# A change to a kernel

A Trainium2 kernel in Tile for eight cores. Each change is traced through the code before it is run; then its result is given, and at the end why.

## The inputs

From the reference program:

~~~python
D_MODEL = 2048
BATCH = 1
SEQ = 256
DEPTH = 1
GLA_HEADS = 4
GLA_DK = D_MODEL // 16
GLA_DV = D_MODEL // 8
GLA_GATE_RANK = 16
GLA_GATE_TAU = 16.0
GLA_CHUNK = 64
CONV_WIDTH = 4
NSA_HEADS = 8
NSA_KV_HEADS = 2
NSA_GROUP = NSA_HEADS // NSA_KV_HEADS
NSA_HEAD_DIM = 128
CMP_BLOCK = 32
CMP_STRIDE = 16
CMP_HIDDEN = 128
SEL_BLOCK = 64
SEL_TOPK = 16
WINDOW = 512
Q_BLOCK = 128
D_FF = -(-8 * D_MODEL // (3 * 256)) * 256
EPS = 1e-6
NEG = -1e30
GLA_QK = GLA_HEADS * GLA_DK
GLA_VW = GLA_HEADS * GLA_DV
GLA_QKV = 2 * GLA_QK + GLA_VW
NSA_QW = NSA_HEADS * NSA_HEAD_DIM
NSA_KVW = NSA_KV_HEADS * NSA_HEAD_DIM
MIX_WIDTH = GLA_VW + NSA_QW
PROJ_SIZES = (GLA_QKV, GLA_GATE_RANK, GLA_VW, NSA_QW, NSA_KVW, NSA_KVW, NSA_KVW, NSA_KVW, NSA_KVW, NSA_KVW, 3 * NSA_HEADS)
PROJ_WIDTH = sum(PROJ_SIZES)
kernel_name = 'hybrid_gla_nsa_block'
_drawn_inputs = setup_float32
def setup_float32(seed: int = 0) -> dict:
    key = jax.random.key(0)
    ks = jax.random.split(key, 22)
    def dense(k, shape, fan_in):
        return jax.random.normal(k, shape, jnp.float32) * fan_in ** -0.5
    def gain(k, d):
        return 1.0 + 0.02 * jax.random.normal(k, (DEPTH, d), jnp.float32)
    dh = NSA_HEAD_DIM
    return {
        'x': jax.random.normal(ks[0], (BATCH, SEQ, D_MODEL), jnp.float32),
        'attn_norm_g': gain(ks[1], D_MODEL),
        'w_in': dense(ks[2], (DEPTH, D_MODEL, PROJ_WIDTH), D_MODEL),
        'gla_conv_w': dense(ks[3], (DEPTH, CONV_WIDTH, GLA_QKV), CONV_WIDTH),
        'gla_gate_w2': dense(ks[4], (DEPTH, GLA_GATE_RANK, GLA_QK), GLA_GATE_RANK),
        'gla_gate_b': 0.02 * jax.random.normal(ks[5], (DEPTH, GLA_QK), jnp.float32),
        'gla_norm_g': gain(ks[6], GLA_DV),
        'nsa_q_norm_g': gain(ks[7], dh),
        'nsa_kc_norm_g': gain(ks[8], dh),
        'nsa_ks_norm_g': gain(ks[9], dh),
        'nsa_kw_norm_g': gain(ks[10], dh),
        'cmp_k_pos': 0.1 * jax.random.normal(ks[11], (DEPTH, CMP_BLOCK, dh), jnp.float32),
        'cmp_k_w1': dense(ks[12], (DEPTH, CMP_BLOCK * dh, CMP_HIDDEN), CMP_BLOCK * dh),
        'cmp_k_w2': dense(ks[13], (DEPTH, CMP_HIDDEN, dh), CMP_HIDDEN),
        'cmp_v_pos': 0.1 * jax.random.normal(ks[14], (DEPTH, CMP_BLOCK, dh), jnp.float32),
        'cmp_v_w1': dense(ks[15], (DEPTH, CMP_BLOCK * dh, CMP_HIDDEN), CMP_BLOCK * dh),
        'cmp_v_w2': dense(ks[16], (DEPTH, CMP_HIDDEN, dh), CMP_HIDDEN),
        'w_out': dense(ks[17], (DEPTH, MIX_WIDTH, D_MODEL), MIX_WIDTH),
        'ffn_norm_g': gain(ks[18], D_MODEL),
        'w_gate': dense(ks[19], (DEPTH, D_MODEL, D_FF), D_MODEL),
        'w_up': dense(ks[20], (DEPTH, D_MODEL, D_FF), D_MODEL),
        'w_down': dense(ks[21], (DEPTH, D_FF, D_MODEL), D_FF),
    }
def setup_float32(seed=0):
    import zlib
    import numpy as np
    out = dict(_drawn_inputs(seed))
    spreads = {}
    factors = {'attn_norm_g': 4.508,
     'gla_gate_w2': 4.034,
     'gla_gate_b': 187.674,
     'gla_norm_g': 6.426,
     'nsa_q_norm_g': 8.0,
     'nsa_kc_norm_g': 200.0,
     'nsa_ks_norm_g': 8.0,
     'nsa_kw_norm_g': 8.0,
     'cmp_k_pos': 8.0,
     'ffn_norm_g': 13.061,
     'cmp_v_pos': 8.0}
    for name, (base, spread) in spreads.items():
        noise = np.random.default_rng([zlib.crc32(name.encode()), seed]).standard_normal(out[name].shape)
        drawn = base * np.exp(spread * noise) if base else spread * noise
        out[name] = __import__('jax').numpy.asarray(drawn.astype(out[name].dtype))
    for name, factor in factors.items():
        out[name] = (out[name] * factor).astype(out[name].dtype)
    return out
def setup_inputs():
    return {k: jnp.asarray(v).astype(jnp.bfloat16) for k, v in setup_float32(0).items()}
~~~

## The kernel

This version passes the check below. Parts that the changes do not touch are left out, as marked.

~~~python
import concourse.bass as bass
from concourse import mybir
from concourse.masks import make_identity
F32 = mybir.dt.float32
F16 = mybir.dt.float16
BF = mybir.dt.bfloat16
A = mybir.ActivationFunctionType
OP = mybir.AluOpType
AX = mybir.AxisListType
ALL8 = ("core_a", "core_b", "hbm")
GROUPS = [list(range(8))]
EPS = 1e-6
NEG = -1e30
FF = 704
CHUNKS = ((0, 384), (384, 320))
def input_shard_spec():
    return {
        "w_out": (None, None, ALL8),
        "w_gate": (None, None, ALL8),
        "w_up": (None, None, ALL8),
        "w_down": (None, None, ALL8),
        "ffn_norm_g": (None, ALL8),
    }
def kernel(tc, ins, outs):
# ... lines 25 to 29 left out
    with (
        tc.tile_pool(name="sb", bufs=1) as sb,
        tc.tile_pool(name="wk", bufs=2) as wk,
# ... lines 33 to 35 left out
        tc.tile_pool(name="ps", bufs=8, space=bass.MemoryType.PSUM) as pp,
    ):
        ea = sb
        def bank(shape, dtype=F32, name="bk"):
            return pp.tile(shape, dtype, name=name, tag="bk")
        send_kv = sb.tile([128, 8, 256], F16, name="send_kv")
        recv_kv = sb.tile([128, 8, 256], F16, name="recv_kv")
        send_h = sb.tile([128, 30], F16, name="send_h")
        recv_h = sb.tile([128, 8, 30], F16, name="recv_h")
        send_d = sb.tile([128, 4], F32, name="send_d")
        recv_d = [sb.tile([128, 8, 4], F32, name=f"recv_d{i}") for i in range(5)]
        send_m = [sb.tile([128, 256], BF, name=f"send_m{i}") for i in range(2)]
        recv_m = [sb.tile([128, 8, 256], BF, name=f"recv_m{i}") for i in range(2)]
        send_g = [sb.tile([128, 128], F32, name=f"send_g{i}") for i in range(2)]
        recv_g = [sb.tile([128, 8, 128], F32, name=f"recv_g{i}") for i in range(2)]
        send_s = [sb.tile([128, 1], F32, name=f"send_s{i}") for i in range(2)]
        recv_s = [sb.tile([128, 8, 1], F32, name=f"recv_s{i}") for i in range(2)]
        send_f = [[sb.tile([128, 384], BF, name=f"send_f{i}{c}") for c in range(2)] for i in range(2)]
        recv_f = [[sb.tile([128, 8, 384], BF, name=f"recv_f{i}{c}") for c in range(2)] for i in range(2)]
        recv_n = [recv_f[i][0][:].rearrange("p r c -> p (r c)")[:, 0:2048].rearrange("p (r c) -> p r c", r=8) for i in range(2)]
        send_o = [sb.tile([128, 256], BF, name=f"send_o{i}") for i in range(2)]
        h32 = [sb.tile([128, 256], F32, name=f"h32{i}") for i in range(2)]
        rf = [sb.tile([128, 1], F32, name=f"rf{i}") for i in range(2)]
        rowT = sb.tile([128, 18], F32, name="rowT")
        wo = sb.tile([128, 16, 256], BF, name="wo")
        xm = sb.tile([128, 2, 256], BF, name="xm")
        wg = sb.tile([128, 16, FF], BF, name="wg")
        wu = sb.tile([128, 16, FF], BF, name="wu")
        id_bf = sb.tile([128, 128], BF, name="id_bf")
        id_f = sb.tile([128, 128], F32, name="id_f")
        ones_bf = sb.tile([128, 1], BF, name="ones_bf")
        hTs = [sb.tile([128, 2, 128], F32, name=f"hT{i}") for i in range(2)]
        sqhs = [sb.tile([128, 2, 128], BF, name=f"sqh{i}") for i in range(2)]
        mhalf = sb.tile([128, 4], F32, name="mhalf")
        recv_o = [wo[:].rearrange("p (i r) c -> p i r c", i=2)[:, i] for i in range(2)]
        recvs = [recv_kv, recv_h, *recv_d, *recv_m, *recv_g, *recv_s, *recv_f[0], *recv_f[1], wo]
        xt = ea.tile([128, 2, 2048], BF, name="xt")
# ... lines 73 to 75 left out
        rows = ea.tile([18, 128], BF, name="rows")
        nc.scalar.dma_start(out=rows[0:16, :], in_=ins["attn_norm_g"][0].rearrange("(k p) -> k p", p=128))
        nc.scalar.dma_start(out=rows[16:18, :], in_=ins["ffn_norm_g"][0].rearrange("(k p) -> k p", p=128))
        id_h = ea.tile([128, 128], F16, name="id_h")
        wz = ea.tile([128, 128], BF, name="wz")
        warm = ea.tile([128, 4], F32, name="warm")
        w = ea.tile([128, 16, 792], BF, name="w")
        wd = w[:].rearrange("p k n -> p (k n)")[:, 0:12288].rearrange("p (r m n) -> p r m n", r=8, m=6)
        nT = ea.tile([128, 16, 256], F16, name="nT")
        ssq = [ea.tile([128, 2], F32, name=f"ssq{i}") for i in range(2)]
        rstd = [ea.tile([128, 1], F32, name=f"rstd{i}") for i in range(2)]
        dg = [ea.tile([128, 128], F16, name=f"dg{i}") for i in range(2)]
# ... lines 88 to 91 left out
        SYNC = mybir.DependencyInfo(mybir.DependencyClass.Sync, mybir.DependencyReason.DATA)
        chain = []
        def track(d, *after):
            if len(chain) > 2:
                tc.add_manual_dep(d.ins, chain[-3].ins.name, SYNC, reason="bounded prefetch depth")
            for one in after:
                tc.add_manual_dep(d.ins, one.ins.name, SYNC, reason="the exchange goes first")
            chain.append(d)
        def load_ffn(c, qr, *after, which=(0, 1)):
            c0, n = CHUNKS[c]
            for dst, nm in [((wg, "w_gate"), (wu, "w_up"))[one] for one in which]:
                track(nc.sync.dma_start(
                    out=dst[:, qr * 4:qr * 4 + 4, c0:c0 + n],
                    in_=ins[nm][0][qr * 512:qr * 512 + 512, c0:c0 + n].rearrange("(k p) n -> p k n", p=128),
                ), *after)
        def load_part(c, k0, n_k, one, *after):
            c0, n = CHUNKS[c]
            dst, nm = ((wg, "w_gate"), (wu, "w_up"))[one]
            track(nc.sync.dma_start(
                out=dst[:, k0:k0 + n_k, c0:c0 + n],
                in_=ins[nm][0][k0 * 128:(k0 + n_k) * 128, c0:c0 + n].rearrange("(k p) n -> p k n", p=128),
            ), *after)
        def load_out(*after):
            track(nc.sync.dma_start(out=wo[:], in_=ins["w_out"][0].rearrange("(k p) n -> p k n", p=128)), *after)
            track(nc.sync.dma_start(out=xm[:], in_=x[:, bass.ds(pid * 256, 256)].rearrange("(i p) n -> p i n", p=128)))
        def keep_warm(n):
            pw = bank([128, 128])
            for _ in range(n):
                nc.tensor.matmul(pw[:], id_bf[:], id_bf[:], start=True, stop=True)
        def load_cols(dst0, n, src0):
            nc.sync.dma_start(
                out=w[:, :, dst0:dst0 + n],
                in_=w_in[:, src0].rearrange("(k p) n -> p k n", p=128),
            )
        def rsqrt_mean(dst, src, n):
            nc.vector.tensor_scalar(dst, src, 1.0 / n, EPS, OP.mult, OP.add)
            nc.gpsimd.tensor_tensor(dst, dst, mhalf[0:dst.shape[0], 0:dst.shape[1]], OP.pow)
        def prologue(warmups, early=None):
            nc.vector.memset(wz[:], 1.0)
            nc.vector.memset(mhalf[:], -0.5)
            nc.vector.memset(send_d[:], 0.0)
            nc.scalar.activation(warm[:], mhalf[:], A.Exp)
            make_identity(nc, id_bf[:])
            gather(s_d, recv_d[0], send_d)
            pw_ = bank([128, 128])
            for _ in range(warmups):
                nc.tensor.matmul(pw_[:], wz[:], wz[:], start=True, stop=True)
            nc.vector.memset(ones_bf[:], 1.0)
            for i in range(2):
                nc.vector.memset(send_f[i][1][64:128, 256:384], 0.0)
            if early is not None:
                early()
            nc.vector.tensor_copy(id_h[:], id_bf[:])
            pt = bank([128, 18], BF)
            nc.tensor.transpose(pt[:], rows[:], id_bf[0:18, 0:18])
            if warmups > 16:
                keep_warm(14)
            def square_sum(i, m):
                nc.scalar.activation(jka[:, 0:m], xt[:, i, 0:m], A.Square, scale=2048 ** -0.5, accum_out=ssq[i][:, 0:1])
                nc.vector.scalar_tensor_tensor(
                    jkb[:, 0:2048 - m], xt[:, i, m:2048], 1.0 / 2048, xt[:, i, m:2048], OP.mult, OP.mult,
                    accum_out=ssq[i][:, 1:2],
                )
            def inverse(i):
                nc.vector.scalar_tensor_tensor(rstd[i][:], ssq[i][:, 0:1], EPS, ssq[i][:, 1:2], OP.add, OP.add)
                nc.gpsimd.tensor_tensor(rstd[i][:], rstd[i][:], mhalf[:, 0:1], OP.pow)
# ... lines 158 to 162 left out
            nc.vector.tensor_copy(rowT[:], pt[:])
            nc.vector.tensor_copy(id_f[:], id_bf[:])
            for i in range(2):
                for kk in range(4):
                    pb = bank([128, 4, 128])
                    for a in range(4):
                        k = 4 * kk + a
                        nc.tensor.matmul(pb[:, a, :], xt[:, i, k * 128:(k + 1) * 128], dg[i][:], start=True, stop=True)
                    if kk % 2 == 0 or (i == 1 and kk == 3):
                        nc.vector.tensor_tensor(
# ... lines 173 to 178 left out
                        for a in range(4):
                            k = 4 * kk + a
                            nc.scalar.activation(nT[:, k, i * 128:(i + 1) * 128], pb[:, a, :], A.Copy, scale=rowT[:, k:k + 1])
        def proj_T(dst, c0, m):
            for k in range(16):
                nc.tensor.matmul(dst, w[:, k, c0:c0 + m], nT[:, k, :], start=k == 0, stop=k == 15)
        def proj(dst, i, c0, n):
            for k in range(16):
                nc.tensor.matmul(dst, nT[:, k, i * 128:(i + 1) * 128], w[:, k, c0:c0 + n], start=k == 0, stop=k == 15)
        with tc.collective(replica_groups=GROUPS, shared_outs=[r[:] for r in recvs], sems=17) as cc:
            s_d, s_kv, s_h, *s_all = cc.sems
            s_m, s_g, s_f, s_o, s_s, s_n = s_all[0:2], s_all[2:4], s_all[4:8], s_all[8:10], s_all[10:12], s_all[12:14]
            def gather(s, dst, src):
                dst, src = dst[:], src[:]
                n = cc.remote_dma_broadcast_einops(dst, src, remote_sem=s, repeat="R p f -> S p R f")
                cc.wait_inc(s, n, acquire=[dst])
            def send_on(s, dst, src):
                return cc.remote_dma_broadcast_einops(dst[:], src[:], remote_sem=s, repeat="R p f -> S p R f")
            def mixed_arrivals(i, n):
                cc.wait_inc(s_m[i], n, acquire=[recv_m[i][:], recv_d[3 + i][:]])
                cc.wait_inc(s_n[i], n, acquire=[recv_n[i][:], recv_d[3 + i][:]])
            def scatter(s, dst, src):
                dst, src = dst[:], src[:]
                n = cc.remote_dma_broadcast_einops(dst, src, remote_sem=s, rearrange="R P S F -> S P R F")
                cc.wait_inc(s, n, acquire=[dst])
            def nsa(kind):
                chain.clear()
                kv = "kv".index(kind)
                lo = 4 + 2 * kv
                j = nc.s_assert_within(pid, lo, lo + 1, skip_runtime_bounds_check_because="only cores lo and lo + 1 run this arm") - 4
                w1 = wg[:, :, 384:640]
                w2 = ea.tile([128, 128], BF, name="w2")
                rows3 = ea.tile([4, 128], BF, name="rows3")
                rowsp = ea.tile([16, 256], BF, name="rowsp")
                row3T = ea.tile([128, 4], F32, name="row3T")
                posT = ea.tile([128, 2, 16], F16, name="posT")
                qh = ea.tile([128, 2, 256], F16, name="qh")
                gate3 = ea.tile([128, 2, 6], F32, name="gate3")
                load_cols(0, 256, bass.ds(j * 256 + 4624, 256))
                load_cols(520, 128, bass.ds(j * 128 + 4112, 128))
                nc.sync.dma_start(out=rowsp[:], in_=ins[f"cmp_{kind}_pos"][0].rearrange("(g u) d -> g (u d)", u=2))
                for n, nm in enumerate(("nsa_q_norm_g", "nsa_kc_norm_g", "nsa_ks_norm_g", "nsa_kw_norm_g")):
                    nc.sync.dma_start(out=rows3[n:n + 1, :], in_=ins[nm][0:1, :])
                nc.sync.dma_start(out=w2[:], in_=ins[f"cmp_{kind}_w2"][0])
                load_cols(512, 6, bass.ds(j * 6 + 5648, 6))
                for half in range(2):
                    nc.sync.dma_start(
                        out=w[:, 8 * half:8 * half + 8, 256:512],
                        in_=w_in[1024 * half:1024 * half + 1024, bass.ds(j * 256 + 3088, 256)].rearrange("(k p) n -> p k n", p=128),
                    )
                nc.sync.dma_start(out=w1, in_=ins[f"cmp_{kind}_w1"][0].rearrange("(g p e) n -> p g (e n)", p=128, e=2))
                pw = ea.tile([128, 2, 2], F32, name="pw")
                perm = ea.tile([128, 2, 2, 128], F16, name="perm")
                def early():
                    nc.vector.memset(pw[:, 0, :], -0.5)
                    nc.vector.memset(pw[:, 1, :], 0.0)
                    nc.vector.memset(perm[:], 0.0)
                    nc.vector.memset(send_kv[:, 0:4, :], 0.0)
                prologue(32 if kv == 0 else 10, early)
                mcaus = ea.tile([128, 128], BF, name="mcaus")
# ... lines 239 to 242 left out
                mcmp = ea.tile([128, 2, 2, 15], BF, name="mcmp")
# ... lines 244 to 248 left out
                valid = ea.tile([128, 2], F32, name="valid")
# ... lines 250 to 256 left out
                gs = wk.tile([128, 3], F32, name="gs")
                rk = wk.tile([128, 2, 2], F32, name="rk")
                for i in range(2):
# ... lines 260 to 262 left out
                    if i == 1:
                        p3 = bank([128, 4], BF)
                        nc.tensor.transpose(p3[:], rows3[:], id_bf[0:4, 0:4])
                        ppos = bank([128, 2, 16], BF)
                        for e in range(2):
                            nc.tensor.transpose(ppos[:, e, :], rowsp[:, e::2], id_bf[0:16, 0:16])
                        nc.vector.tensor_copy(row3T[:], p3[:])
                        nc.vector.tensor_copy(posT[:], ppos[:])
                        nc.vector.tensor_scalar(gs[:], row3T[:, 1:4], row3T[:, 0:1], 128 ** -0.5, OP.mult, OP.mult)
                    for v in range(2):
                        kj = wk.tile([128, 128], F32, name="kj")
# ... lines 274 to 279 left out
                    )
                    kv_ready = nc.vector.tensor_tensor(
                        send_kv[:, 4:8, i * 128:(i + 1) * 128].rearrange("p (v two) d -> p v two d", two=2),
                        pk[:].rearrange("p (v d) -> p v d", v=2).unsqueeze(2).to_broadcast([128, 2, 2, 128]),
# ... lines 284 to 289 left out
                cT = ea.tile([128, 256], F16, name="cT")
# ... lines 291 to 293 left out
                ca = ea.tile([128, 2, 16, 15], F16, name="ca")
                def arrange():
                    pca = bank([128, 2, 256])
                    for e in range(2):
                        for u in range(2):
                            nc.tensor.matmul(pca[:, e, 0:255], perm[:, e, u, :], cT[:, u:u + 255], start=u == 0, stop=u == 1)
                    for e in range(2):
                        src = pca[:, e, :].rearrange("p (b g two) -> p g b two", g=8, two=2)[:, :, :, 0]
                        for half in range(2):
                            nc.vector.tensor_tensor(
                                ca[:, e, 8 * half:8 * half + 8, :], src[:, :, half:half + 15],
                                posT[:, e, 8 * half:8 * half + 8].unsqueeze(2).to_broadcast([128, 8, 15]), OP.add,
                            )
                ht = wk.tile([128, 15], F32, name="ht")
                hb = wk.tile([128, 15], F16, name="hb")
                zz = wk.tile([15, 128], F16, name="zz")
                dzz = wk.tile([15, 2, 15], F16, name="dzz")
                zj = wk.tile([15, 128], F32, name="zj")
                rc = wk.tile([15, 1], F32, name="rc")
                rq = [ea.tile([128, 2], F32, name=f"rq{i}") for i in range(2)]
                gt = wk.tile([128, 2, 6], F32, name="gt")
                qT = ea.tile([128, 2, 2, 128], F16, name="qT")
                kT = ea.tile([128, 2, 256], F16, name="kT")
                kvs = recv_kv[:, 4:8, :].rearrange("p s (i d) -> p s i d", i=2)
                pqs = [None, None]
                def gate_logits(i):
                    nc.scalar.activation(gt[:, i, :], pqs[i][:, 256:262], A.Tanh, scale=0.5)
                def turn_q(i, pqt):
                    for hh in range(2):
                        nc.tensor.transpose(pqt[:, hh, :], qh[:, i, hh * 128:(hh + 1) * 128], id_h[:])
                    nc.scalar.copy(qT[:, i], pqt[:])
# ... lines 325 to 329 left out
                for hh in range(2):
                    qj = wk.tile([128, 128], F32, name="qj")
# ... lines 332 to 340 left out
                )
                ph = bank([128, 15])
                pqt = [bank([128, 2, 128], F16) for _ in range(2)]
                pks = [bank([128, 256], F16) for _ in range(2)]
# ... lines 345 to 350 left out
                for hh in range(2):
                    qj = wk.tile([128, 128], F32, name="qj")
# ... lines 353 to 358 left out
                for n in range(32):
                    g, e = n // 2, n % 2
                    nc.tensor.matmul(ph[:], w1[:, g, e * 128:(e + 1) * 128], ca[:, e, g, :], start=n == 0, stop=n == 31)
                    if n == 19:
                        for a in range(2):
# ... lines 364 to 367 left out
                        for hh in range(2):
                            nc.tensor.transpose(pqt[1][:, hh, :], qh[:, 1, hh * 128:(hh + 1) * 128], id_h[:])
                nc.scalar.activation(ht[:], ph[:], A.Tanh, scale=0.5)
                nc.scalar.copy(qT[:, 1], pqt[1][:])
                nc.vector.scalar_tensor_tensor(hb[:], ht[:], 1.0, ph[:], OP.add, OP.mult)
                gate_logits(1)
                nc.gpsimd.tensor_scalar(gate3[:], gt[:], 0.5, 0.5, OP.mult, OP.add)
# ... lines 375 to 379 left out
                nms = [ea.tile([128, 2, 2], F32, name=f"nm{i}") for i in range(2)]
                sms = [ea.tile([128, 2, 2], F32, name=f"sm{i}") for i in range(2)]
                cfs = [ea.tile([128, 2, 2], F32, name=f"cf{i}") for i in range(2)]
                dcf = after_x[:, 0:1024].rearrange("p (u t) -> p u t", u=8)
                def top(i, hh):
                    nc.vector.tensor_reduce(nms[i][:, hh, :], pscs[i, hh][:], AX.X, OP.max, negate=True)
                    if i == 1:
                        nc.vector.tensor_tensor(
                            nms[1][:, hh, :], nms[1][:, hh, :], rq[1][:, hh:hh + 1].to_broadcast([128, 2]), OP.mult
                        )
                def exps(i, hh, parts=(0, 1)):
                    if parts[0] == 0:
                        prs[i, hh] = ea.tile([128, 2, 128 * (i + 1)], BF, name=f"pr{i}{hh}")
                    pr = prs[i, hh]
                    for a in parts:
                        nc.scalar.activation(
                            pr[:, a, :], pscs[i, hh][:, a, :], A.Exp, scale=rq[1][:, hh:hh + 1] if i == 1 else 1.0,
                            bias=nms[i][:, hh, a:a + 1], accum_out=sms[i][:, hh, a:a + 1],
                        )
                def scores(i, hh):
                    S = 128 * (i + 1)
                    ps_ = pscs[i, hh] = bank([128, 2, S])
                    for a in range(2):
                        nc.tensor.matmul(ps_[:, a, :], qT[:, i, hh, :], kT[:, a, 0:S], start=True, stop=False)
                        nc.tensor.matmul(ps_[:, a, S - 128:S], id_bf[:], mcaus[:], start=False, stop=True)
                def weights(i, done=False):
                    if not done:
                        nc.vector.reciprocal(cfs[i][:], sms[i][:])
                    nc.vector.tensor_tensor(
                        cfs[i][:], cfs[i][:], gate3[:, i, :].rearrange("p (h c) -> p h c", c=3)[:, :, 1:3], OP.mult
                    )
                def weigh(i, hh, on=nc.vector, parts=(0, 1)):
                    for a in parts:
                        on.tensor_scalar(dcf[:, 4 * i + 2 * hh + a, :], id_bf[:], cfs[i][:, hh, a:a + 1], None, OP.mult)
                poms = {}
                prTs = {}
                ppts = {}
                def spread(i, hh, copy):
                    prT = prTs[i, hh] = ea.tile([128, 2, 128 * (i + 1)], BF, name=f"prT{i}{hh}")
                    copy(prT[:], ppts[i, hh][:])
                def turn(i, hh, copy=None):
                    S = 128 * (i + 1)
                    ppt = ppts[i, hh] = bank([128, 2, S])
                    for a in range(2):
                        for t in range(i + 1):
                            nc.tensor.matmul(
                                ppt[:, a, t * 128:(t + 1) * 128], prs[i, hh][:, a, t * 128:(t + 1) * 128],
                                dcf[:, 4 * i + 2 * hh + a, :], start=True, stop=True,
                            )
                    if copy is not None:
                        spread(i, hh, copy)
                def values(i, hh):
                    po = poms[i, hh] = bank([128, 128])
                    for a in range(2):
                        for t in range(i + 1):
                            nc.tensor.matmul(
                                po[:], kvs[:, 2 * a + 1, t, :], prTs[i, hh][:, a, t * 128:(t + 1) * 128],
                                start=a == 0 and t == 0, stop=False,
                            )
                kcT = ea.tile([128, 15], F16, name="kcT")
                vcT = ea.tile([128, 15], F16, name="vcT")
                vc = ea.tile([15, 128], F16, name="vc")
                sc = [wk.tile([128, 2, 15], F32, name=f"sc{i}") for i in range(2)]
                sg = [wk.tile([128, 2, 15], F32, name=f"sgc{i}") for i in range(2)]
                mx4 = wk.tile([128, 4], F32, name="mx4")
                smc = [wk.tile([128, 2], F32, name=f"smc{i}") for i in range(2)]
                pcb = [wk.tile([128, 2, 15], BF, name=f"pcb{i}") for i in range(2)]
                def wide(ap):
                    return ap.unsqueeze(2).to_broadcast([128, 2, 15])
                def blend_sum(i):
                    nc.vector.tensor_reduce(smc[i][:], sc[i][:], AX.X, OP.add)
                    nc.gpsimd.tensor_tensor(sg[i][:], sc[i][:], wide(gate3[:, i, 0::3]), OP.mult)
                def blend(i):
                    nc.vector.tensor_tensor(pcb[i][:], sg[i][:], wide(smc[i][:]), OP.mult)
                pcT = wk.tile([15, 2, 2, 128], BF, name="pcT")
                ppcs = {}
                def turn_blocks(i, copy=nc.vector.tensor_copy):
                    ppc = ppcs[i] = bank([15, 2, 128], BF)
                    for hh in range(2):
                        nc.tensor.transpose(ppc[:, hh, :], pcb[i][:, hh, :], id_bf[:])
                    if copy is not None:
                        copy(pcT[:, i], ppc[:])
                def blocks(i):
                    for hh in range(2):
                        nc.tensor.matmul(poms[i, hh][:], vc[:], pcT[:, i, hh, :], start=False, stop=True)
                scores(0, 0)
                nc.tensor.matmul(pz[:], hb[:], w2[:], start=True, stop=True)
                scores(0, 1)
                scores(1, 0)
                pzt = bank([128, 2, 15])
                scores(1, 1)
                pwarm = bank([128, 128])
                def stay_warm(n):
                    for _ in range(n):
                        nc.tensor.matmul(pwarm[:], id_bf[:], id_bf[:], start=True, stop=True)
                def top_part(i, hh, a):
                    return nc.vector.tensor_reduce(nms[i][:, hh, a:a + 1], pscs[i, hh][:, a, :], AX.X, OP.max, negate=True)
                def top_scale(hh):
                    nc.vector.tensor_tensor(
                        nms[1][:, hh, :], nms[1][:, hh, :], rq[1][:, hh:hh + 1].to_broadcast([128, 2]), OP.mult
                    )
# ... lines 481 to 490 left out
                top_part(1, 0, 1)
                stay_warm(4)
                nc.tensor.matmul(pzt[:].rearrange("p n b -> p (n b)"), zz[:], dzz[:].rearrange("p n b -> p (n b)"), start=True, stop=True)
                h_ready = nc.vector.tensor_copy(send_h[:].rearrange("p (n b) -> p n b", n=2), pzt[:])
                gather(s_h, recv_h, send_h)
                stay_warm(21)
                top_scale(0)
                nc.vector.reciprocal(cfs[0][:], sms[0][:])
                top_part(1, 1, 0)
                exps(1, 0)
                weights(0, done=True)
                top_part(1, 1, 1)
                nc.vector.tensor_scalar(kcT[:], recv_h[:, kv + 4, 0:15], gs[:, 0:1], None, OP.mult)
# ... lines 504 to 509 left out
                for i, hh in units:
                    u = 2 * i + hh
                    nc.tensor.matmul(pcc[:, u, :], qT[:, i, hh, :], kcT[:], start=True, stop=False)
                    nc.tensor.matmul(pcc[:, u, :], id_bf[:], mcmp[:, i, hh, :], start=False, stop=True)
                pvc = bank([15, 128], F16)
                nc.tensor.transpose(pvc[:], vcT[:], id_h[:])
                nc.scalar.copy(vc[:], pvc[:])
                turn(0, 0)
                nc.vector.tensor_reduce(mx4[:], pcc[:], AX.X, OP.max)
                stay_warm(5)
                turn(0, 1)
                nc.vector.tensor_tensor(sc[0][:], pcc[:, 0:2, :], wide(mx4[:, 0:2]), OP.subtract)
                nc.vector.tensor_tensor(sc[1][:], pcc[:, 2:4, :], wide(mx4[:, 2:4]), OP.subtract)
                nc.scalar.activation(sc[0][:], sc[0][:], A.Exp)
                spread(0, 0, nc.scalar.copy)
                exps(1, 1, (1,))
                spread(0, 1, nc.scalar.copy)
                nc.vector.tensor_tensor(sc[1][:], sc[1][:], wide(rq[1][:]), OP.mult)
                nc.scalar.activation(sc[1][:], sc[1][:], A.Exp)
                blend_sum(0)
                nc.vector.reciprocal(smc[0][:], smc[0][:])
                values(0, 0)
                stay_warm(5)
                blend(0)
                turn_blocks(0, None)
                nc.vector.reciprocal(cfs[1][:], sms[1][:])
                values(0, 1)
                stay_warm(6)
                weights(1, done=True)
                weigh(1, 1, on=nc.gpsimd, parts=(0,))
                weigh(1, 0, parts=(0,))
                nc.vector.tensor_copy(pcT[:, 0], ppcs[0][:])
                weigh(1, 0, parts=(1,))
                blend_sum(1)
                weigh(1, 1, parts=(1,))
                blocks(0)
                turn(1, 0)
                m0_ready = nc.scalar.copy(send_m[0][:, 0:128], poms[0, 0][:])
                nc.vector.tensor_copy(send_m[0][:, 128:256], poms[0, 1][:])
                mixed_arrivals(0, send_on(s_n[0], recv_n[0], send_m[0]))
                nc.vector.reciprocal(smc[1][:], smc[1][:])
                blend(1)
                stay_warm(2)
                spread(1, 0, nc.scalar.copy)
                prT11 = prTs[1, 1] = ea.tile([128, 2, 256], BF, name="prT11")
                for a, copy in enumerate((nc.vector.tensor_copy, nc.scalar.copy)):
                    ppt = bank([128, 256])
                    for t in range(2):
                        nc.tensor.matmul(
                            ppt[:, t * 128:(t + 1) * 128], prs[1, 1][:, a, t * 128:(t + 1) * 128], dcf[:, 6 + a, :],
                            start=True, stop=True,
                        )
                    copy(prT11[:, a, :], ppt[:])
                stay_warm(2)
                turn_blocks(1)
                stay_warm(1)
                values(1, 0)
                values(1, 1)
                blocks(1)
                nc.scalar.copy(send_m[1][:, 0:128], poms[1, 0][:])
                m_ready = nc.vector.tensor_copy(send_m[1][:, 128:256], poms[1, 1][:])
                mixed_arrivals(1, send_on(s_n[1], recv_n[1], send_m[1]))
                load_out(kv_ready)
                load_part(0, 0, 3, 0)
                load_part(0, 3, 1, 0, c_ready)
                load_ffn(0, 0, c_ready, which=(1,))
                load_ffn(0, 1, c_ready)
                load_ffn(0, 2, m0_ready, which=(0,))
            def gla():
                h = nc.s_assert_within(pid, 0, 3, skip_runtime_bounds_check_because="this arm runs on cores 0 to 3 only")
                chain.clear()
                load_cols(256, 16, slice(2048, 2064))
                load_cols(272, 128, bass.ds(h * 128 + 512, 128))
                gw2 = ea.tile([16, 128], BF, name="gw2")
                nc.sync.dma_start(out=gw2[:], in_=ins["gla_gate_w2"][0][:, bass.ds(h * 128, 128)])
                rows2 = ea.tile([17, 128], BF, name="rows2")
                cw = ins["gla_conv_w"][0]
                for c, c0 in enumerate((h * 128, h * 128 + 512, h * 256 + 1024, h * 256 + 1152)):
                    nc.sync.dma_start(out=rows2[4 * c:4 * c + 4, :], in_=cw[:, bass.ds(c0, 128)])
                nc.sync.dma_start(out=rows2[16:17, :], in_=ins["gla_gate_b"][0:1, bass.ds(h * 128, 128)])
                load_cols(400, 128, bass.ds(h * 128, 128))
                load_cols(528, 256, bass.ds(h * 256 + 1024, 256))
                load_cols(0, 256, bass.ds(h * 256 + 2064, 256))
                gnb = ea.tile([128, 256], BF, name="gnb")
                nc.sync.dma_start(out=gnb[:], in_=ins["gla_norm_g"][0:1, :].to_broadcast([128, 256]))
                load_out()
                load_ffn(0, 0)
                load_ffn(0, 1)
                load_ffn(0, 2, which=(0,))
                prologue(10)
                gather(s_kv, recv_d[1], send_d)
                gather(s_h, recv_d[2], send_d)
                for i in range(2):
                    send_on(s_n[i], recv_d[3 + i], send_d)
                tri = ea.tile([128, 128], F32, name="tri")
                nc.gpsimd.memset(tri[:], 1.0)
                nc.gpsimd.affine_select(
                    out=tri[:], in_=tri[:], pattern=[[1, 128]], compare_op=OP.is_ge, fill=0.0, base=0, channel_multiplier=-1
                )
                st = ea.tile([128, 384], BF, name="st")
# ... lines 610 to 613 left out
                row2T = ea.tile([128, 17], F32, name="row2T")
                lrT = ea.tile([16, 256], F16, name="lrT")
                uq = [ea.tile([128, 256], F16, name=f"uq{c}") for c in range(4)]
                diag = ea.tile([128, 16, 128], F16, name="diag")
                qk = ea.tile([128, 4, 256], BF, name="qk")
                Bc = ea.tile([128, 256], F32, name="Bc")
                qt = ea.tile([128, 256], BF, name="qt")
                vt = ea.tile([128, 2, 256], BF, name="vt")
                plr = [bank([128, 16]) for _ in range(2)]
                lr = ea.tile([128, 2, 16], F16, name="lr")
# ... lines 624 to 630 left out
                def diags(c, on=nc.vector):
                    for t in range(4):
                        jj = 4 * c + t
                        on.tensor_scalar(diag[:, jj, :], id_h[:], row2T[:, jj:jj + 1], None, OP.mult)
                pus, ths, pcv = {}, {}, {}
                def project(c, c0, between=None):
                    pu = pus[c] = bank([128, 256])
                    for k in range(16):
                        nc.tensor.matmul(pu[:], w[:, k, c0:c0 + 128], nT[:, k, :], start=k == 0, stop=k == 15)
                        if between is not None:
                            between(k)
                def keep(c):
                    nc.vector.tensor_copy(uq[c][:], pus[c][:])
                def conv(c):
                    pv = pcv[c] = bank([128, 256])
                    for t in (3, 2, 1, 0):
                        s = 3 - t
                        nc.tensor.matmul(pv[:, s:256], diag[:, 4 * c + t, :], uq[c][:, 0:256 - s], start=t == 3, stop=t == 0)
                    th = ths[c] = wk.tile([128, 256], F32, name="th")
                    nc.scalar.activation(th[:], pv[:], A.Tanh, scale=0.5)
                def silu(c):
                    nc.vector.scalar_tensor_tensor(qk[:, c, :], ths[c][:], 1.0, pcv[c][:], OP.add, OP.mult)
# ... lines 653 to 655 left out
                def gate_logits(k):
                    if k == 1:
                        nc.tensor.transpose(p2[:], rows2[:], id_bf[0:17, 0:17])
                        nc.vector.tensor_copy(row2T[:], p2[:])
                    if k == 6:
                        for i in range(2):
                            nc.tensor.transpose(plt[:, i * 128:(i + 1) * 128], lr[:, i, :], id_h[:])
                        nc.scalar.copy(lrT[:], plt[:])
                    if k == 12:
                        nc.tensor.matmul(pz[:], gw2[:], lrT[:], start=True, stop=True)
                project(1, 272, gate_logits)
                diags(1)
                diags(2, nc.gpsimd)
                diags(3, nc.gpsimd)
                za = ea.tile([128, 256], F32, name="za")
                zm = ea.tile([128, 256], F32, name="zm")
# ... lines 672 to 680 left out
                refs = wk.tile([128, 8], F32, name="refs")
                nc.vector.tensor_scalar(refs[:], Bc[:, 15::32], 1.0 / 16, None, OP.mult)
                qx = ea.tile([128, 256], F32, name="qx")
                bq = ea.tile([128, 256], F32, name="bq")
                def decays(rs):
                    for r in rs:
                        n = 32 * (r + 1)
                        nc.scalar.activation(kx[:, r, 0:n], Bc[:, 0:n], A.Exp, scale=-1.0 / 16, bias=refs[:, r:r + 1])
                def keys(rs):
                    for r in rs:
                        n = 32 * (r + 1)
                        nc.vector.scalar_tensor_tensor(
                            ke[:, r, 0:n], kx[:, r, 0:n], 1e30, qk[:, 1, 0:n], OP.min, OP.mult
                        )
# ... lines 695 to 719 left out
                def similarity(k):
                    if k == 3:
                        pst = bank([128, 384])
                        for r in range(8):
                            nc.tensor.matmul(
                                pst[:, 32 * r:32 * r + 32], ke[:, r, 0:128], qt[:, 32 * r:32 * r + 32], start=True, stop=True
                            )
                        for r in range(4, 8):
                            nc.tensor.matmul(
                                pst[:, 128 + 32 * r:160 + 32 * r], ke[:, r, 128:256], qt[:, 32 * r:32 * r + 32],
                                start=True, stop=True,
                            )
                        nc.scalar.copy(st[:, 128:256], pst[:, 128:256])
# ... lines 733 to 738 left out
                def out_gate(i, between, then=None):
                    pog = bank([128, 256])
                    for k in range(16):
                        nc.tensor.matmul(pog[:], nT[:, k, i * 128:(i + 1) * 128], w[:, k, 0:256], start=k == 0, stop=k == 15)
                        between(k)
                    sg = wk.tile([128, 256], F32, name="sg")
                    if then is not None:
                        then()
                    nc.scalar.activation(sg[:], pog[:], A.Tanh, scale=0.5)
                    nc.vector.scalar_tensor_tensor(sg[:], sg[:], 1.0, pog[:], OP.add, OP.mult)
                    return sg
                def turn_v(k):
                    similarity(k)
                    if k == 12:
                        pvs = [bank([128, 256], BF) for _ in range(2)]
                        for i in range(2):
                            for c in range(2):
                                nc.tensor.transpose(pvs[i][:, c * 128:(c + 1) * 128], qk[:, 2 + c, i * 128:(i + 1) * 128], id_bf[:])
                        nc.vector.tensor_copy(vt[:, 0, :], pvs[0][:])
                        nc.scalar.copy(vt[:, 1, :], pvs[1][:])
                rs = [wk.tile([128, 1], F32, name=f"rs{i}") for i in range(2)]
                pos_ = []
                mxs = [wk.tile([128, 256], BF, name=f"mx{i}") for i in range(2)]
                pms = []
                def turn_mixed(i):
                    pms.append(bank([128, 256], BF))
                    for c in range(2):
                        nc.tensor.transpose(pms[i][:, c * 128:(c + 1) * 128], mxs[i][:, c * 128:(c + 1) * 128], id_bf[:])
                def send_mixed(i):
                    ready = nc.scalar.copy(send_m[i][:], pms[i][:])
                    mixed_arrivals(i, send_on(s_m[i], recv_m[i], send_m[i]))
                    return ready
                sg0 = out_gate(0, turn_v)
                yr = wk.tile([128, 256], F32, name="jk")
                def mix(k):
                    if k == 1:
                        for i in range(2):
                            po = bank([128, 256])
                            pos_.append(po)
                            if i == 0:
                                nc.tensor.matmul(po[:], st[:, 0:128], vt[:, 0, :], start=True, stop=True)
                            else:
                                nc.tensor.matmul(po[:], st[:, 128:256], vt[:, 0, :], start=True, stop=False)
                                nc.tensor.matmul(po[:], st[:, 256:384], vt[:, 1, :], start=False, stop=True)
                            jk = wk.tile([128, 256], F32, name="jk")
                            nc.scalar.activation(jk[:], po[:], A.Square, scale=1.0 / 16, accum_out=rs[i][:])
                            nc.vector.tensor_scalar(rs[i][:], rs[i][:], 4.0, 4 * EPS, OP.mult, OP.add)
                            nc.gpsimd.tensor_tensor(rs[i][:], rs[i][:], mhalf[:, 0:1], OP.pow)
                            if i == 0:
                                nc.vector.tensor_tensor(sg0[:], sg0[:], gnb[:], OP.mult)
                        nc.vector.scalar_tensor_tensor(mxs[0][:], pos_[0][:], rs[0][:], sg0[:], OP.mult, OP.mult)
                        nc.vector.scalar_tensor_tensor(yr[:], pos_[1][:], rs[1][:], gnb[:], OP.mult, OP.mult)
                    if k == 14:
                        turn_mixed(0)
                sg1 = out_gate(1, mix, lambda: send_mixed(0))
                nc.vector.tensor_tensor(mxs[1][:], yr[:], sg1[:], OP.mult)
                turn_mixed(1)
                m_ready = send_mixed(1)
                load_ffn(0, 2, m_ready, which=(1,))
            def tail(warmups, late):
                keep_warm(warmups)
                def send_squares(i):
                    pss = bank([128, 1])
                    for c in range(2):
                        nc.tensor.matmul(pss[:], sqhs[i][:, c, :], ones_bf[:], start=c == 0, stop=c == 1)
                    nc.vector.tensor_copy(send_s[i][:], pss[:])
                    gather(s_s[i], recv_s[i], send_s[i])
                def root(i):
                    nc.vector.tensor_reduce(rf[i][:], recv_s[i][:].rearrange("p r o -> p o r"), AX.X, OP.add)
                    rsqrt_mean(rf[i][:], rf[i][:], 1)
                for i in range(2):
                    sqh = sqhs[i]
                    phs = []
                    def part(c, ks):
                        for k in ks:
                            nc.tensor.matmul(
                                phs[c][:], wo[:, k, c * 128:(c + 1) * 128],
                                (recv_m if k < 8 else recv_n)[i][:, k // 2, (k % 2) * 128:(k % 2) * 128 + 128],
                                start=False, stop=k == 15,
                            )
                    for c in range(2):
                        ph = bank([128, 128])
                        phs.append(ph)
                        nc.tensor.matmul(ph[:], xm[:, i, c * 128:(c + 1) * 128], id_bf[:], start=True, stop=False)
                    for c in range(2):
                        part(c, range(8))
                    for c in range(2):
                        ph = phs[c]
                        part(c, range(8, 16))
                        g_ready = nc.vector.tensor_scalar(
                            send_g[i][:, c * 64:(c + 1) * 64].bitcast(BF), ph[:], rowT[:, 16 + c:17 + c], None, OP.mult
                        )
                        nc.scalar.activation(sqh[:, c, :], ph[:], A.Square, scale=2048 ** -0.5)
                        if (i, c) == (1, 0):
                            send_squares(0)
                    gather(s_g[i], recv_g[i], send_g[i])
                    if i == 0:
                        if late:
                            load_ffn(0, 2, g_ready, which=(1,))
                        load_ffn(0, 3, g_ready)
                        load_ffn(1, 0, g_ready)
                    for c in range(2):
                        nc.scalar.copy(hTs[i][:, c, :], phs[c][:])
                for qr in range(1, 4):
                    load_ffn(1, qr, g_ready)
                wdn = ins["w_down"][0].rearrange("(r f) n -> f r n", r=8)
                for m in range(5):
                    track(nc.sync.dma_start(out=wd[:, :, m, :], in_=wdn[m * 128:m * 128 + 128]))
                for e in range(2):
                    track(nc.sync.dma_start(out=wd[64 * e:64 * e + 64, 0::2, 5, :], in_=wdn[640:704, e::2]))
                def finish(i, c, hd):
                    n = CHUNKS[c][1]
                    phd = bank([128, 3, 128], BF)
                    for m in range(3):
                        mw = min(128, n - 128 * m)
                        nc.tensor.transpose(phd[0:mw, m, :], hd[:, m * 128:m * 128 + mw], id_bf[:])
                    sf = send_f[i][c][:].rearrange("p (m t) -> p m t", m=3)
                    if c == 0:
# ... lines 857 to 861 left out
                def h_rows(i):
                    pht = bank([128, 256])
                    for c in range(2):
                        nc.tensor.transpose(pht[:, c * 128:(c + 1) * 128], hTs[i][:, c, :], id_f[:])
                    nc.scalar.copy(h32[i][:], pht[:])
# ... lines 867 to 869 left out
                def down(i, ks):
                    if pds[i] is None:
                        pds[i] = bank([128, 256], name=f"pd{i}")
                    for n in ks:
                        c, r, m = tiles[n]
                        nc.tensor.matmul(
                            pds[i][:], recv_f[i][c][:, r, m * 128:m * 128 + 128], wd[:, r, 3 * c + m, :],
                            start=n == 0, stop=n == 43,
                        )
                def pair_up(i):
                    last = recv_f[i][1][:, :, 256:384]
                    nc.vector.tensor_copy(last[64:128, 0::2, :], last[0:64, 1::2, :])
                pending = None
                for c, (c0, n) in enumerate(CHUNKS):
                    for i in range(2):
# ... lines 885 to 895 left out
                                if pending is not None:
                                    finish(*pending)
                                if c == 1:
                                    h_rows(i)
                        sl = wk.tile([128, 384], F32, name="sl")
                        nc.scalar.activation(sl[:, 0:n], pg[:], A.Silu, scale=rf[i][:])
                        hd = wk.tile([128, 384], BF, name="hd")
                        nc.vector.scalar_tensor_tensor(hd[:, 0:n], pu[:], rf[i][:], sl[:, 0:n], OP.mult, OP.mult)
                        pending = (i, c, hd)
                down(0, range(0, 8))
                finish(*pending)
                pair_up(0)
                down(0, range(8, 44))
                pair_up(1)
                for i in range(2):
                    if i == 1:
                        down(1, range(44))
                    nc.vector.tensor_tensor(send_o[i][:], pds[i][:], h32[i][:], OP.add)
                    gather(s_o[i], recv_o[i], send_o[i])
                    nc.sync.dma_start(
                        out=out[0, i * 128:(i + 1) * 128, :], in_=recv_o[i].rearrange("p r c -> p (r c)")
                    )
            with tc.If(pid >= 4) as arm:
                with tc.If(pid < 6) as half:
                    nsa("k")
                    tail(1, True)
                with half.Else():
                    nsa("v")
                    tail(1, True)
            with arm.Else():
                gla()
                tail(12, False)
~~~

## The check

Each version is built for the chip and then run in the instruction-level simulator with its race detector on. The run must end, and the outputs must be finite and agree with the reference within bounds. A version can fail by a data race, a semaphore race, a deadlock, NaN or inf, wrong values, a read of memory that it has not written, or a refusal by the build. The simulator fills memory that was never written with NaN and refuses most reads of bytes that still belong to an earlier tile. Tile gives a tile its slot at its first write; tiles of one tag take their slots in the order in which the code first writes them, while other ready work may be reordered; a deadlock over slots is found when the kernel is built.

## Change 1, to the kernel above

~~~diff
--- before.py
+++ after.py
@@ -201,8 +201,16 @@
                 dst, src = dst[:], src[:]
                 n = cc.remote_dma_broadcast_einops(dst, src, remote_sem=s, rearrange="R P S F -> S P R F")
                 cc.wait_inc(s, n, acquire=[dst])
+            outs_ = [[], []]
+            def open_out(i):
+                for c in range(2):
+                    ph = bank([128, 128])
+                    outs_[i].append(ph)
+                    nc.tensor.matmul(ph[:], xm[:, i, c * 128:(c + 1) * 128], id_bf[:], start=True, stop=False)
             def nsa(kind):
                 chain.clear()
+                for o in outs_:
+                    o.clear()
                 kv = "kv".index(kind)
                 lo = 4 + 2 * kv
                 j = nc.s_assert_within(pid, lo, lo + 1, skip_runtime_bounds_check_because="only cores lo and lo + 1 run this arm") - 4
@@ -534,7 +542,7 @@
                 turn_blocks(0, None)
                 nc.vector.reciprocal(cfs[1][:], sms[1][:])
                 values(0, 1)
-                stay_warm(6)
+                stay_warm(8)
                 weights(1, done=True)
                 weigh(1, 1, on=nc.gpsimd, parts=(0,))
                 weigh(1, 0, parts=(0,))
@@ -562,14 +570,14 @@
                     copy(prT11[:, a, :], ppt[:])
                 stay_warm(2)
                 turn_blocks(1)
-                stay_warm(1)
+                load_out(kv_ready)
+                open_out(0)
                 values(1, 0)
                 values(1, 1)
                 blocks(1)
                 nc.scalar.copy(send_m[1][:, 0:128], poms[1, 0][:])
                 m_ready = nc.vector.tensor_copy(send_m[1][:, 128:256], poms[1, 1][:])
                 mixed_arrivals(1, send_on(s_n[1], recv_n[1], send_m[1]))
-                load_out(kv_ready)
                 load_part(0, 0, 3, 0)
                 load_part(0, 3, 1, 0, c_ready)
                 load_ffn(0, 0, c_ready, which=(1,))
@@ -578,6 +586,8 @@
             def gla():
                 h = nc.s_assert_within(pid, 0, 3, skip_runtime_bounds_check_because="this arm runs on cores 0 to 3 only")
                 chain.clear()
+                for o in outs_:
+                    o.clear()
                 load_cols(256, 16, slice(2048, 2064))
                 load_cols(272, 128, bass.ds(h * 128 + 512, 128))
                 gw2 = ea.tile([16, 128], BF, name="gw2")
@@ -796,7 +806,9 @@
                 m_ready = send_mixed(1)
                 load_ffn(0, 2, m_ready, which=(1,))
             def tail(warmups, late):
-                keep_warm(warmups)
+                if warmups:
+                    open_out(0)
+                    keep_warm(warmups)
                 def send_squares(i):
                     pss = bank([128, 1])
                     for c in range(2):
@@ -808,7 +820,7 @@
                     rsqrt_mean(rf[i][:], rf[i][:], 1)
                 for i in range(2):
                     sqh = sqhs[i]
-                    phs = []
+                    phs = outs_[i]
                     def part(c, ks):
                         for k in ks:
                             nc.tensor.matmul(
@@ -816,10 +828,8 @@
                                 (recv_m if k < 8 else recv_n)[i][:, k // 2, (k % 2) * 128:(k % 2) * 128 + 128],
                                 start=False, stop=k == 15,
                             )
-                    for c in range(2):
-                        ph = bank([128, 128])
-                        phs.append(ph)
-                        nc.tensor.matmul(ph[:], xm[:, i, c * 128:(c + 1) * 128], id_bf[:], start=True, stop=False)
+                    if i == 1:
+                        open_out(1)
                     for c in range(2):
                         part(c, range(8))
                     for c in range(2):
@@ -918,10 +928,10 @@
             with tc.If(pid >= 4) as arm:
                 with tc.If(pid < 6) as half:
                     nsa("k")
-                    tail(1, True)
+                    tail(0, True)
                 with half.Else():
                     nsa("v")
-                    tail(1, True)
+                    tail(0, True)
             with arm.Else():
                 gla()
                 tail(12, False)
~~~

### Trace

1. Hunks in the diff's order.
 - New `outs_` (two Python lists) and `open_out(i)`: two tag-"bk" tiles [128,128] F32, each opened by a matmul of `xm[:, i, ...]` by `id_bf` with start=True, stop=False.
 - `nsa` clears both lists.
 - `stay_warm(6)` becomes 8, on `pwarm`.
 - `stay_warm(1)` goes; `load_out(kv_ready)` and `open_out(0)` stand in its place, before `values(1, 0)`. The later `load_out` goes.
 - `gla` clears both lists.
 - `tail`: `open_out(0)` and `keep_warm` only if `warmups` is nonzero; `phs = outs_[i]`; the opening loop becomes `if i == 1: open_out(1)`.
 - Both NSA arms call `tail(0, True)`.

2. List contents, arm by arm. Arm "k": cleared, then `open_out(0)` in `nsa` gives `outs_[0]` two tiles. `tail(0)` skips its own opening. Trip i=0 takes `phs = outs_[0]`, length 2; trip i=1 takes the empty `outs_[1]`, and `open_out(1)` appends to the same list object, so `phs[0]` and `phs[1]` exist before `part`. Arm "v": `o.clear()` drops the previous arm's tiles, then the same. Arm gla: cleared, `tail(12)` opens 0 and then warms. Could a tile from another If arm be used? Without the clears `outs_[0]` would hold four entries in arm "v" and six in gla, and index 0 would be arm k's; the two `clear()` loops close that. `part` is called only within its own trip, so its closure over `phs` and `i` is current.

3. Who writes `xm` before `open_out(0)` in `nsa`? `load_out` issues `xm[:]` from `x` on sync just above, in program order, and Tile orders the matmul behind that DMA. Shapes: xm [128,2,256]; `xm[:, 0, 0:128]` is a BF [128,128] stationary operand, `id_bf` is BF [128,128], and the output is 512 B per partition in one bank. SBUF operands and a PSUM output suit TensorE. In gla, `load_out()` ran before `prologue`.

4. Does the moved load change the chain? `track` links to `chain[-3]` once more than two entries exist. In `nsa` the chain is cleared at the start and every printed earlier load uses `nc.sync.dma_start` directly. Before and after, the entries run wo, xm, load_part(0,0,3,0), and so on, so every index names the same predecessor. `kv_ready` is bound in the key/value loop far above. The `SYNC` edge points backwards.

5. Can the moved wo DMA overwrite live bytes? `wo` has its own tile; `w1` lies in `wg[:, :, 384:640]`, another tile. `recv_o` is a view of `wo`, filled by the remote `gather(s_o[i], ...)` at the end. A peer sends that only after `down`, which needs every core's `recv_f` share. This core's share comes from `finish`, whose input needs the normalised h, built from the `part` matmuls over `wo`. So remote writes still follow the load and its reads. (`finish` is partly left out; its sending lines are not guessed at, and nothing there changes.)

6. Does TensorE now wait for something that waits for TensorE? The queue has `open_out(0)` before `values(1, 0)`. `open_out(0)` needs xm; the xm DMA has no added dependency, and the wo DMA ahead of it on sync needs `kv_ready`, a vector op whose input `pk` was produced far earlier. The loads gated by `c_ready` and `m0_ready` come after it on sync. Neither DMA needs `values`, `blocks` or the second mixed send. The stall is finite, and peers waiting on `s_n[1]` are only delayed.

7. Slots: eight banks. At `open_out(0)`, which tiles are still open?
 - `pscs`: last readers are the `exps`, ending with `exps(1, 1, (1,))`, earlier.
 - `pcc`: read by `mx4` and the two subtractions, earlier. `pvc`, `pzt`: copied earlier.
 - `poms[0,*]`: read by the two send_m[0] copies, earlier.
 - `ppts[1,0]`: read by `spread(1, 0)`. The two `ppt` of unit 1,1: read by `copy`. `ppcs[0]`, `ppcs[1]`: read by the pcT copies.
 - `pwarm`: last use is now `stay_warm(2)` before `turn_blocks(1)`, so it ends earlier than before.

 Thus every printed bank's last accessor precedes `open_out` in program order, and none of those readers needs the two new banks. Some earlier allocations stand in omitted lines; their visible uses also end above.

8. Carry on with the two held banks: `poms[1,0]` and `poms[1,1]` make four, read by the send_m[1] copies. In `tail`, `open_out(1)` needs two more: outs 0 (2), outs 1 (2), `pss` (1), at most seven even with `poms[1]` still held. `outs_[0]` ends at the hTs copies of trip 0, whose inputs are received data and not a later bank. No cycle over slots appears. gla: `pms[1]` is copied by `send_mixed(1)`, then outs 0 (2) and `pw` (1); `pw` is never read and ends with its matmuls. Opening before warming only swaps which bank is claimed first.

9. Does an open accumulation survive the matmuls between opening and `part`? The Trainium skill's PSUM page says a start flag clears written-bits over its whole 2 KiB bank in the quadrants it writes. The `poms` tiles that `values` and `blocks` write and the ph tiles each sit in their own bank, since PSUM tiles are padded to one and two live tiles do not share. Hence the bits of `outs_[0]` stay set, and `part` with start=False adds through k=15. Each tile still gets xm plus 16 products. Vector and scalar read `ph` only after k=15, by Tile's dependency.

10. Removed warming: `pw` in the NSA tails and one `stay_warm` feed no reader; two extra `pwarm` matmuls overwrite with start=True. No semaphore or `wait_inc` went with them. The order of `mixed_arrivals(0)`, `mixed_arrivals(1)` and the tail's gathers is untouched, so increments per semaphore stay the same.

11. Weighing: no fault was reached. The riskiest new access is the early read of `xm` into banks held across the rest of `nsa`; it is closed by `load_out(kv_ready)` directly above it, and the held slots by the fact that all earlier bank readers precede it. The remaining doubt is bank use in omitted lines. Forecast: the version is expected to pass.

Verdict before the run: it passes the check (chance of passing: 88 in 100).

### Result

The version passed the check.

## Why change 1 passed

A near version read memory that it had not written, or went out of bounds:

~~~text
concourse.bass_interp.WorkerFailure: Worker process crashed during simulation: 5 (exit code 1), 6 (exit code 1), 7 (exit code 1), 8 (exit code 1)
Worker 5 raised RuntimeError: Attempt to read data for sbuf tensor xm_150 (id: 44) accessed memory that's uninitialized
(The other workers' errors are in this exception's `raised`, and on stderr.)
~~~

From that version to this one:

~~~diff
--- before.py
+++ after.py
@@ -571,4 +571,5 @@
                 stay_warm(2)
                 turn_blocks(1)
+                load_out(kv_ready)
                 open_out(0)
                 values(1, 0)
@@ -578,5 +579,4 @@
                 m_ready = nc.vector.tensor_copy(send_m[1][:, 128:256], poms[1, 1][:])
                 mixed_arrivals(1, send_on(s_n[1], recv_n[1], send_m[1]))
-                load_out(kv_ready)
                 load_part(0, 0, 3, 0)
                 load_part(0, 3, 1, 0, c_ready)
~~~

The risk lies in `open_out(0)`, which in `nsa` now reads `xm` well before `tail`. Its matmul takes `xm[:, i, c * 128:(c + 1) * 128]` as an operand, and on cores 4 to 7 the only writer of `xm` is the second `track(nc.sync.dma_start(out=xm[:], ...))` inside `load_out`. Tile takes dependencies from the order in which the code issues accesses, so a read issued ahead of the write gets no producer. The later DMA would instead have to wait for that read.

The near version had that order: `open_out(0)` after `turn_blocks(1)`, with `load_out(kv_ready)` only after `mixed_arrivals(1, ...)`. Its run stopped in workers 5 to 8, likely cores 4 to 7, the NSA arms; the one error printed, worker 5's, says that a read of `xm_150` "accessed memory that's uninitialized". The message names the tensor but not the reader; the repair moves only that load, and `open_out(0)` is the sole reader of `xm` among the lines that it moves past. The gla arm was safe, since its `load_out()` precedes `prologue`.

Here `load_out(kv_ready)` stands directly above `open_out(0)`, so the matmul waits for the DMA. The earlier DMA cannot hang: `kv_ready` is bound far above, and the `xm` load has no extra dependency. In the passing kernel before the change, the opening matmuls sat in `tail`, after every `load_out`. The rule comes from the code, the task's uninitialised-read check and the message.

The trace in hindsight. Step 3 decided it: it names the writer of `xm` and places it above the first read, exactly the difference from the near version. Steps 6 to 8 cover the two other real risks, a stall on the sync queue and the two extra held banks; the count of at most seven of eight banks holds on recount (2 + 2 + 1 + 2). Step 7 leaned in part on left-out lines, where some banks are claimed; the passing build settles that no slot cycle arises. Step 5 leaves the sending lines of `finish` unseen and rests on nothing there that changed. The pass does not settle behaviour on a chip (not run).

To carry over. When a matmul that opens an accumulation is hoisted, find the DMA that fills its operand in each arm and check that it is issued above the new place; then check that load's own dependencies and the banks held longer.
